# A change to a kernel

A Trainium2 kernel in raw Bass. Each change is traced through the code before it is run; then its result is given, and at the end why.

## The inputs

From the reference program:

~~~python
D_MODEL = 1024
BATCH = 1
SEQ = 256
DEPTH = 2
DEC_BATCH = 8
DEC_SEQ = 1
PAST_LEN = 1024
PAGE_SIZE = 128
BRANCH_W = D_MODEL // 2
HEAD_DIM = 64
ROPE_THETA = 500000.0
EPS = 1e-6
NEG = -1e30
FORCE = 1e9
Q_BLOCK = 128
HG_HEADS = 4
HG_K = BRANCH_W // HG_HEADS
HG_V = BRANCH_W // HG_HEADS
HG_CHUNK = 64
DSA_HEADS = BRANCH_W // HEAD_DIM
DSA_KV_HEADS = 2
IDX_HEADS = 8
IDX_DIM = 64
DSA_TOPK = 256
NSA_HEADS = BRANCH_W // HEAD_DIM
NSA_KV_HEADS = 2
CMP_BLOCK = 32
CMP_STRIDE = 16
CMP_HIDDEN = HEAD_DIM
SEL_BLOCK = 64
SEL_TOPN = 16
WINDOW = 512
DSA_KV_W = DSA_KV_HEADS * HEAD_DIM
NSA_KV_W = NSA_KV_HEADS * HEAD_DIM
IN_SPLITS = (
    HG_HEADS * HG_K, HG_HEADS * HG_K, HG_HEADS * HG_V, BRANCH_W,
    DSA_HEADS * HEAD_DIM, DSA_KV_W, DSA_KV_W, IDX_HEADS * IDX_DIM, IDX_DIM, IDX_HEADS, BRANCH_W,
    NSA_HEADS * HEAD_DIM, NSA_KV_W, NSA_KV_W, NSA_KV_W, NSA_KV_W, NSA_KV_W, NSA_KV_W, NSA_HEADS * 3, BRANCH_W,
    D_MODEL, D_MODEL, D_MODEL,
)
def setup_inputs(seed: int = 0) -> dict:
    key = jax.random.key(seed)
    ks = jax.random.split(key, 20)
    nrm = lambda k, shape, scale: scale * jax.random.normal(k, shape, jnp.float32)
    n_pages = PAST_LEN // PAGE_SIZE
    n_used = DEC_BATCH * n_pages
    n_phys = n_used + (n_used + 3) // 4
    page_table = jax.random.permutation(ks[2], n_phys)[:n_used].reshape(DEC_BATCH, n_pages).astype(jnp.int32)
    wc = min(WINDOW, PAST_LEN)
    return {
        'x_prompt': nrm(ks[0], (BATCH, SEQ, D_MODEL), 1.0),
        'x_sample': nrm(ks[1], (DEC_BATCH, DEC_SEQ, D_MODEL), 1.0),
        'cache_kv': nrm(ks[3], (DEPTH, n_phys, PAGE_SIZE, CACHE_W), 1.0),
        'page_table': page_table,
        'state_win': nrm(ks[4], (DEPTH, DEC_BATCH, wc, WIN_W), 1.0),
        'state_hgrn': nrm(ks[5], (DEPTH, DEC_BATCH, HG_HEADS, HG_K, HG_V), 0.3),
        'norm_g': 1.0 + nrm(ks[6], (DEPTH, D_MODEL), 0.02),
        'w_in': nrm(ks[7], (DEPTH, D_MODEL, IN_COLS), D_MODEL ** -0.5),
        'hgrn_lb_logits': nrm(ks[8], (DEPTH, HG_HEADS * HG_K), 0.5),
        'hgrn_onorm_g': 1.0 + nrm(ks[9], (DEPTH, HG_HEADS * HG_V), 0.02),
        'dsa_qk_norm_g': 1.0 + nrm(ks[10], (DEPTH, 2, HEAD_DIM), 0.02),
        'dsa_idx_k_norm_g': 1.0 + nrm(ks[11], (DEPTH, IDX_DIM), 0.02),
        'nsa_qk_norm_g': 1.0 + nrm(ks[12], (DEPTH, 4, HEAD_DIM), 0.02),
        'nsa_cmp_pe': nrm(ks[13], (DEPTH, 2, CMP_BLOCK, HEAD_DIM), 0.1),
        'nsa_cmp_w1': nrm(ks[14], (DEPTH, 2, CMP_BLOCK * HEAD_DIM, CMP_HIDDEN), (CMP_BLOCK * HEAD_DIM) ** -0.5),
        'nsa_cmp_b1': nrm(ks[15], (DEPTH, 2, CMP_HIDDEN), 0.01),
        'nsa_cmp_w2': nrm(ks[16], (DEPTH, 2, CMP_HIDDEN, HEAD_DIM), CMP_HIDDEN ** -0.5),
        'w_branch': nrm(ks[17], (DEPTH, 3, BRANCH_W, D_MODEL), BRANCH_W ** -0.5),
        'w_out': nrm(ks[18], (DEPTH, D_MODEL, D_MODEL), D_MODEL ** -0.5),
    }
def setup_inputs(seed=0):
    import zlib
    import numpy as np
    out = dict(_drawn_inputs(seed))
    spreads = {}
    factors = {'hgrn_onorm_g': 5.776,
     'dsa_qk_norm_g': 7.088,
     'dsa_idx_k_norm_g': 6.094,
     'nsa_qk_norm_g': 4.405,
     'nsa_cmp_pe': 5.228,
     'nsa_cmp_b1': 43.758}
    for name, (base, spread) in spreads.items():
        noise = np.random.default_rng([zlib.crc32(name.encode()), seed]).standard_normal(out[name].shape)
        drawn = base * np.exp(spread * noise) if base else spread * noise
        out[name] = jnp.asarray(drawn.astype(out[name].dtype))
    for name, factor in factors.items():
        out[name] = (out[name] * factor).astype(out[name].dtype)
    return out
~~~

## The kernel

This version passes the check below. Parts that the changes do not touch are left out, as marked.

~~~python
import numpy as np
import concourse.bass as bass
from concourse import mybir
from contextlib import ExitStack
F32 = mybir.dt.float32
I32 = mybir.dt.int32
ALU = mybir.AluOpType
ACT = mybir.ActivationFunctionType
AXX = mybir.AxisListType.X
D = 1024
LP = 256
NS = 8
LT = LP + NS
DEPTH = 2
# ... lines 15 to 18 left out
HD = 64
NH = 8
KD = D // 128
TOPK_P, TOPK_S = 64, 256
CB, CS = 32, 16
# ... lines 24 to 42 left out
NZ = 28
# ... lines 44 to 46 left out
SLABS = [
# ... lines 48 to 69 left out
FRONT = ["iq0", "iq1", "ikw", "dkv", "n1", "n2", "n3", "dq0", "ss k", "dq1", "nq0", "ss dq", "nq1"]
# ... lines 71 to 79 left out
SLAB_OF = {s[0]: s for s in SLABS}
# ... lines 81 to 100 left out
JOB_AT, LAST_JOB, NJOB = {}, {}, 0
# ... lines 102 to 173 left out
def hybrid_step(nc, x_prompt, x_sample, cache_kv, page_table, state_win, state_hgrn, norm_g, w_in,
# ... lines 175 to 178 left out
    with ctx:
        def sb(name, shape, dt=F32):
            return ctx.enter_context(nc.sbuf_tensor(name, shape, dt))
        def sem(name):
            return ctx.enter_context(nc.semaphore(name))
        ctx.enter_context(nc.allow_non_contiguous_dma(reason="gains and biases of a few hundred elements"))
        cst = sb("cst", [128, NCONST])
        xT = sb("xT", [128, KD, LT])
        hT = sb("hT", [128, KD, LT])
        slab = sb("slab", [128, NSLOT, 2048])
        w1 = sb("w1", [128, 2, ST, 128])
        w2 = sb("w2", [HD, 3, 128])
# ... lines 191 to 204 left out
        gx = sb("gx", [128, KD])
        gains = sb("gains", [128, 7])
        small_row = sb("small_row", [128, 128])
        gains_row, norm_row = small_row[64:71, 0:HD], small_row[32:32 + KD, :]
        pe_row = small_row[0:CB, :].rearrange("p (a d) -> p a d", a=2)
        gho = sb("gho", [128, 4])
        peT = sb("peT", [128, 2, CB])
        b1 = sb("b1", [128, 2])
# ... lines 213 to 219 left out
        epsb = sb("epsb", [128, 1])
# ... lines 221 to 223 left out
        def at(off, *shape, rows=128):
            n = int(np.prod(shape))
            assert off + n <= ARENA, (off, shape)
            v = arena[0:rows, off:off + n]
            if len(shape) == 2:
                v = v.rearrange("p (a b) -> p a b", a=shape[0])
            if len(shape) == 3:
                v = v.rearrange("p (a b c) -> p a b c", a=shape[0], b=shape[1])
            if len(shape) == 4:
                v = v.rearrange("p (a b c d) -> p a b c d", a=shape[0], b=shape[1], c=shape[2])
            return v
        Z = at(0, NZ, LT)
# ... lines 236 to 256 left out
        S = at(14112, NS, 4, 128)
# ... lines 258 to 306 left out
        idle = at(30400, LT)
# ... lines 308 to 313 stand in the diff
            return cst[0:rows, o:o + w]
        ident, head_ones, ones = K("ident"), K("head_ones"), K("ones")
        lvl = K("levels").rearrange("p (l t) -> p l t", l=8).bitcast(I32)
        causal = K("causal")
        ps = ctx.enter_context(nc.psum_tensor("ps", [128, 8, 512], F32))
        all_steps = []
        class Steps:
            def __init__(self, name, steps, lead=0):
                self.sem, self.steps, self.done, self.lead = sem(name), list(steps), 0, lead
                self.n = len(self.steps)
                all_steps.append(self)
            def __call__(self, r, step):
                return r * self.n + (self.steps.index(step) + 1 + self.lead * self.n)
            def before(self, r, step):
                assert self.lead
                return r * self.n + (self.steps.index(step) + 1)
            def mark(self, step):
                assert self.steps[self.done % len(self.steps)] == step, (step, self.steps, self.done)
# ... lines 332 to 338 stand in the diff
        page_in = [[sem(f"page_in{i}{e}") for e in range(2)] for i in range(4)]
        win_in, rows_out, hg_out, hs_out, y_out, win_out = ([sem(f"win_in{i}") for i in range(2)], sem("rows_out"), sem("hg_out"), sem("hs_out"), sem("y_out"),
                                                    sem("win_out"))
        init_done, windows = sem("init_done"), sem("windows")
        x_ready = sem("x_ready")
# ... lines 344 to 354 stand in the diff
        y_v = Steps("y_v", ["y 0", "y 1", "ys"])
        grp_a = Steps("grp_a", ["sq k", "rs k", "sq dq", "rs dq", "sq nq", "rs nq"])
# ... lines 357 to 409 left out
        seq_cols = slice(LP, LT)
# ... lines 411 to 461 left out
        def load_index_keys(engine, l, pair, pages):
            u = pair % 2
            engine.wait_ge(skey_p.sem, skey_p(l, f"T {pair - 2}") if pair >= 2 else skey_p.before(l, f"T {pair + 2}"))
# ... lines 465 to 469 left out
        def load_keys(engine, l, s, odd, pages):
            for k in range(4):
                u = s * 4 + k
                pg = page_rows(l, pages[s, 2 * k + odd])
                if s:
                    engine.wait_ge(pg_p.sem, pg_p(l, f"T {u - 4}"))
                    engine.wait_ge(pg_v.sem, pg_v(l, f"D {u - 4}"))
                engine.dma_start(kst[:, u % 4, odd, 0:128], pg[:, 0:128]).then_inc(page_in[u % 4][odd], 16)
                engine.dma_start(kst[:, u % 4, odd, 128:512], pg[:, 320:704]).then_inc(page_in[u % 4][odd], 16)
        def load_values(engine, l, s, odd, pages):
            for k in range(4):
                pg = page_rows(l, pages[s, 2 * k + odd])
                engine.dma_start(V[:, s, 2 * k + odd, :, :], key_and_selected(pg, 128)).then_inc(v_in[odd], 16)
        def first_keys(engine, l, odd, pages):
            engine.wait_ge(at_p.sem, at_p(l, "o 21"))
            load_keys(engine, l, 0, odd, pages)
            load_values(engine, l, 0, odd, pages)
# ... lines 487 to 511 stand in the diff
                    slot = SLOT_AT[name][0]
# ... lines 513 to 515 left out
                    if at_ >= NSLOT:
# ... lines 517 to 519 left out
                        if old in SLAB_OF:
                            sp.wait_ge(proj_ready, l * NJOB + LAST_JOB[old])
# ... lines 522 to 551 left out
                for h in range(4):
                    sp.dma_start(S[:, :, h, :], state_hgrn[l1, :, h].rearrange("a s k v -> k (a s) v")).then_inc(S_in, 16)
                for name in GATES[3:] + STREAM[len(SLABS):len(SLABS) + 3]:
                    send(name)
                for kv in range(2):
                    for k in range(2):
                        sp.dma_start(w1[:, kv, :, k * HD:k * HD + HD],
                                     nsa_cmp_w1[l, kv].rearrange("(k t q) c -> k q t c", k=2, t=ST)[k]).then_inc(w1_in, 16)
# ... lines 560 to 590 left out
                for a in range(2):
                    sp.wait_ge(spill_out[a], l * 16 + 16)
# ... lines 593 to 599 stand in the diff
                sp.wait_ge(y_a.sem, y_a(0, f"y {t}"))
                sp.wait_ge(y_v.sem, y_v(0, f"y {t}"))
                for i in range(2):
                    sp.dma_start(y_prompt[0, i * 128:i * 128 + 128, t * 512:t * 512 + 512], xr[:, i, t * 512:t * 512 + 512]).then_inc(y_out, 16)
            sp.wait_ge(y_v.sem, y_v(0, "ys"))
            sp.dma_start(y_sample.rearrange("s o d -> s (o d)"), xsr).then_inc(y_out, 16)
            sp.wait_ge(y_out, 80)
        @block.gpsimd
        def _(pool):
            nc.gpsimd.memset(w2[:, :, :], 0.0)
# ... lines 610 to 613 left out
            pool.drain().then_inc(init_done, 1)
            pool.wait_ge(pages_in, 16)
            pages = page_numbers(pool, 1)
            for l in range(DEPTH):
                l1 = bass.ds(l, 1)
# ... lines 619 to 625 left out
                for t in range(2):
                    pool.dma_start(one(p_rows[l1, 0, t * 128:t * 128 + 128, :]), row[:, t, :]).then_inc(rows_out, 16)
                    pool.dma_start(one(p_win[l1, 0, t * 128:t * 128 + 128, :]), wrow[:, t, :]).then_inc(rows_out, 16)
                pool.dma_start(one(s_rows[l1, :, 0, :]), row[0:NS, 2, :]).then_inc(rows_out, 16)
                pool.dma_start(one(s_win[l1, :, WIN - 1, :]), wrow[0:NS, 2, :]).then_inc(rows_out, 16)
                pool.dma_start(s_win[l1, :, 0:WIN - 1, :].rearrange("a s w c -> (a s) w c"),
                               state_win[l1, :, 1:WIN, :].rearrange("a s w c -> (a s) w c")).then_inc(win_out, 16)
                pool.wait_ge(hg_a.sem, hg_a(l, "sfin"))
                pool.dma_start(p_hgrn[l1, 0].rearrange("a h k v -> k (a h) v"), cb[:, :, 0:128]).then_inc(hg_out, 16)
                pool.wait_ge(hg_v.sem, hg_v(l, "sn 1"))
                pool.dma_start(s_hgrn[l1].rearrange("a s h k v -> k (a s) h v"), S[:, :, :, :]).then_inc(hs_out, 16)
# ... lines 637 to 674 left out
            pool.wait_ge(rows_out, DEPTH * 96)
            pool.wait_ge(win_out, DEPTH * 16)
            pool.wait_ge(hg_out, DEPTH * 16)
            pool.wait_ge(hs_out, DEPTH * 16)
        def is_T(job):
            return job[0] not in "VS"
        @block.tensor
        def _(pe):
            mm = nc.tensor.matmul
            def keep_busy(bank, n):
                for _ in range(n):
                    mm(ps[:, bank, 0:LT], idle[:, 0:128], idle, start=True, stop=True)
            pe.wait_ge(idle_set, 1)
            keep_busy(5, 9)
# ... lines 689 to 711 stand in the diff
                    slot, use, dmas = SLOT_AT[name]
                    v = slab_view(name)
                    pe.wait_ge(slab_in[slot], (l * SLOT_DMAS[slot] + dmas) * 16)
                    jobs = SLAB_OF[name][2]
                    for j, job in enumerate(jobs):
# ... lines 717 to 728 stand in the diff
                        elif job[0] == "S":
                            heads = [slab_view(f"hi{i // 2}")[:, :, 128 * (i % 2):128 * (i % 2) + 128] for i in range(4)]
                            for k in range(KD):
                                for i in range(4):
                                    last = mm(ps[eight[i], n % 2, 0:128], hT[:, k, seq_cols], heads[i][:, k, :], start=(k == 0), stop=(k == KD - 1))
                            last.then_inc(proj_ready, 1)
                        else:
                            o, width = job[2], job[3]
# ... lines 737 to 740 left out
                            last.then_inc(proj_ready, 1)
                            if job[1] == "hv":
                                continue
                            pe.wait_ge(proj_free, l * NJOB + (n + 2))
                            for k in range(KD):
                                last = mm(ps[0:NS, (n + 1) % 2, 0:width], hT[:, k, seq_cols], v[:, k, o:o + width],
                                          start=(k == 0), stop=(k == KD - 1))
                            last.then_inc(proj_ready, 1)
                def group(step):
                    name = step[3:]
                    z, n, _, _ = GROUPS[name]
# ... lines 752 to 758 stand in the diff
                    last.then_inc(grp_p.sem, grp_p.mark(f"ss {name}"))
                for name in FRONT:
                    if name in SLAB_OF:
# ... lines 762 to 922 left out
                def outer(i):
                    for h in range(4):
                        last = mm(ps[:, (2, 3, 6, 7)[h], :], HK[eight[h], :], VD[eight[h], 4 * i:4 * i + 4, :], start=True, stop=True)
                    last.then_inc(hg_p.sem, hg_p.mark(f"kv {i}"))
# ... lines 927 to 929 left out
                nc.tensor.transpose(ps[:, 4, all4], od[all4], ident[all4, all4]).then_inc(hg_p.sem, hg_p.mark("odT"))
# ... lines 931 to 933 left out
                pe.wait_ge(hg_a.sem, hg_a(l, "sq"))
# ... lines 935 to 983 left out
                pe.wait_ge(w1_in, l * 64 + 64)
                for kv in range(2):
                    for t in range(ST):
                        last = mm(ps[:, kv, 0:2 * NPB + 2], w1[:, kv, t, :], XP[:, kv, t, :], start=(t == 0), stop=(t == ST - 1))
                    last.then_inc(cp_p.sem, cp_p.mark(f"h {kv}"))
# ... lines 989 to 994 stand in the diff
                pe.wait_ge(cp_a.sem, cp_a(l, "hid 1"))
                for g in range(2):
                    last = mm(ps[0:NCP, 5, g * HD:(g + 1) * HD], hidP[:, 1, g * NPB:g * NPB + NCP], w2[:, 2, 0:HD], start=True, stop=True)
# ... lines 998 to 1000 left out
                for t in range(2):
                    for h in (0, 4, 1, 5, 2, 6, 3, 7):
                        r, j = halves[h // 4], h % 4
                        last = mm(ps[:, 4 + 2 * (h // 4) + t, j * NCP:j * NCP + NCP], Z[r, Z_NQ + j, t * 128:t * 128 + 128], ckP[r, 0:NCP], start=True, stop=True)
# ... lines 1005 to 1049 left out
                def compress(s, part):
# ... lines 1051 to 1054 left out
                    kv = part // 2
# ... lines 1056 to 1108 left out
                nc.tensor.transpose(ps[0:NCS, 4, 0:ROWS], sc4[0:ROWS, 0:NCS], ident[0:ROWS, 0:ROWS]).then_inc(dc_p.sem, dc_p.mark("t cmp"))
# ... lines 1110 to 1126 left out
                nc.tensor.transpose(ps[0:NS, 4, 384:448], dr[0:ROWS, 32:32 + NS], ident[0:ROWS, 0:ROWS]).then_inc(dc_p.sem, dc_p.mark("PT"))
# ... lines 1128 to 1148 left out
                pe.wait_ge(dc_v.sem, dc_v(l, "scaled"))
# ... lines 1150 to 1167 left out
                                last = mm(ps[:, d % 4, 0:LT], v[:, j, dd * 128:dd * 128 + 128], Y[:, a, j, :], start=(j == 0), stop=(j == 3))
                            last.then_inc(ga_p.sem, ga_p.mark(f"b {a} {d}"))
# ... lines 1170 to 1176 stand in the diff
                    last.then_inc(y_p.sem, y_p.mark(f"y {k}"))
# ... lines 1178 to 1184 stand in the diff
                    if ends and d >= 2:
# ... lines 1186 to 1198 stand in the diff
        IW_SCALE = NH ** -0.5 * HD ** -0.5
        taken = float(np.float32(TAKEN))
        @block.scalar
        def _(act):
            A = nc.scalar.activation
            def copy(out, in_, scale=1.0):
                return A(out, in_, ACT.Copy, scale=scale)
            def silu_gates(a):
                y = Y[:, a].rearrange("p a j t -> p (a j t)")
# ... lines 1208 to 1222 stand in the diff
                def evacuate(name, only=None):
                    for j, job in enumerate(SLAB_OF[name][2]):
                        if only not in (None, j):
                            continue
                        n = JOB_AT[name, j]
                        act.wait_ge(proj_ready, l * NJOB + (n + 1))
                        src = ps[0:min(job[3], 128), n % 2, 0:LT]
                        if job[0] == "F":
                            A(fT[:, job[1], :], src, ACT.Sigmoid)
                            A(kT[:, job[1], :], src, ACT.Sigmoid, scale=-1.0).then_inc(proj_free, 1)
                            continue
                        if job[0] == "S":
                            for i in range(4):
                                last = copy(HVs[eight[i], :], ps[eight[i], n % 2, 0:128])
                            last.then_inc(proj_free, 1)
                            continue
                        if name == "ikw":
# ... lines 1240 to 1243 left out
                            copy(Z[0:56, Z_IW, :], ps[HD:120, n % 2, 0:LT]).then_inc(proj_free, 1)
                            continue
                        if job[0] == "Y":
                            copy(Y[:, job[1] // 4, job[1] % 4, :], src).then_inc(proj_free, 1)
                            continue
                        if job[1] in SQUARES and job[0] == "T":
                            b, i, group = SQUARES[job[1]]
                            copy(Z[:, job[1], :], src)
                            A(SQ[b][:, i, :], src, ACT.Square).then_inc(proj_free, 1)
                            if job[1] == (Z_NWK if group == "k" else GROUPS[group][0] + 3):
                                act.drain().then_inc(grp_a.sem, grp_a.mark(f"sq {group}"))
                            continue
                        if job[0] == "T":
                            A(Z[0:job[3], job[1], :], src, ACT.Silu if name[:2] == "hq" else ACT.Copy).then_inc(proj_free, 1)
                            continue
                        dst = {"rows": row, "win": wrow, "hv": HV}[job[1]]
                        w, o = job[3], job[4]
                        copy(dst[:, 0:2, o:o + w], ps[:, n % 2, :].rearrange("p (t c) -> p t c", t=2)[:, :, 0:w]).then_inc(proj_free, 1)
                        if job[1] == "hv":
                            continue
                        act.wait_ge(proj_ready, l * NJOB + (n + 2))
                        copy(dst[0:NS, 2, o:o + w], ps[0:NS, (n + 1) % 2, 0:w]).then_inc(proj_free, 1)
                def roots(name):
                    n = GROUPS[name][1]
                    act.wait_ge(grp_p.sem, grp_p(l, f"ss {name}"))
                    act.wait_ge(grp_v.sem, grp_v(l, f"zr {BEFORE[name]}"))
# ... lines 1270 to 1276 stand in the diff
                        roots(name[3:])
# ... lines 1278 to 1281 left out
                for t in range(3):
                    n = 128 if t < 2 else NS
                    b = 2 + 2 * t
                    copy(row[0:n, t, 0:448], ps[0:n, b, 0:448])
                    copy(row[0:n, t, 448:832], ps[0:n, b + 1, 0:384])
# ... lines 1287 to 1290 left out
                copy(iwP, ps[:, 2, 0:2 * NH].rearrange("p (t h) -> p t h", t=2), IW_SCALE).then_inc(pidx_a.sem, pidx_a.mark("iw"))
# ... lines 1292 to 1296 left out
                def relus(n):
# ... lines 1298 to 1300 left out
                    A(RL[:, n % 2, :], ps[:, 4 + n % 2, 0:384], ACT.Relu).then_inc(pidx_a.sem, pidx_a.mark(f"relu {n}"))
# ... lines 1302 to 1320 left out
                A(D_, fT[:, :, 0:LP], ACT.Ln).then_inc(hg_a.sem, hg_a.mark("ln"))
# ... lines 1322 to 1325 left out
                A(E_, E_, ACT.Exp).then_inc(hg_a.sem, hg_a.mark("e 0"))
                evacuate("hi1", 0)
                act.wait_ge(skey_p.sem, skey_p(l, "dot 3"))
                A(RI, ps[:, 6, :], ACT.Relu).then_inc(sidx_a.sem, sidx_a.mark("relu"))
# ... lines 1330 to 1332 left out
                def take(bank, func=ACT.Copy):
                    n = next(mixes)
                    act.wait_ge(mx_p.sem, mx_p(l, f"m {n}"))
                    A(mix_at[n], ps[:, bank, 0:LT], func).then_inc(mx_a.sem, mx_a.mark(f"m {n}"))
                for i in range(1, 9):
                    act.wait_ge(hg_v.sem, hg_v(l, f"d {i}"))
                    A(DE[i % 2], DE[i % 2], ACT.Exp).then_inc(hg_a.sem, hg_a.mark(f"e {i}"))
                    evacuate(*next(gates))
                act.wait_ge(hg_p.sem, hg_p(l, "a 7"))
                copy(AT[:, 2, :, :], ps[:, 6, :].rearrange("p (h t) -> p h t", h=4)).then_inc(hg_a.sem, hg_a.mark("far"))
# ... lines 1343 to 1349 left out
                copy(M_[:, 1, :].rearrange("p (b c) -> p b c", b=2), ps[:, 2:4, :]).then_inc(hg_a.sem, hg_a.mark("kfT"))
                act.wait_ge(hg_p.sem, hg_p(l, "kd"))
                copy(HK[all4], ps[all4, 5, 0:128]).then_inc(hg_a.sem, hg_a.mark("kd"))
                evacuate(*next(gates))
                act.wait_ge(hg_p.sem, hg_p(l, "sfin"))
                copy(cb[:, :, 0:128], ps[:, 4, :].rearrange("p (h v) -> p h v", h=4)).then_inc(hg_a.sem, hg_a.mark("sfin"))
# ... lines 1356 to 1359 left out
                copy(od[all4], ps[all4, 5, 128:256]).then_inc(hg_a.sem, hg_a.mark("od"))
                act.wait_ge(hg_p.sem, hg_p(l, "odT"))
                copy(HO[:, :, seq_cols], ps[:, 4, 0:128].rearrange("p (h s) -> p h s", h=4)[:, :, 0:NS]).then_inc(hg_a.sem, hg_a.mark("odT"))
                act.drain()
                A(HSQ, HO.rearrange("p h t -> p (h t)"), ACT.Square).then_inc(hg_a.sem, hg_a.mark("sq"))
# ... lines 1365 to 1430 left out
                def shift(s):
                    act.wait_ge(dc_p.sem, dc_p(l, f"h {s}"))
                    copy(hbd, ps[HD:128, 6 + s % 2, 0:256].rearrange("p (x n) -> p x n", x=4)[:, :, 1:]).then_inc(dc_a.sem, dc_a.mark(f"hb {s}"))
                def hidden(s):
                    act.wait_ge(dc_v.sem, dc_v(l, f"sum {s}"))
# ... lines 1436 to 1438 left out
                def take_compressed(s):
                    act.wait_ge(dc_p.sem, dc_p(l, f"w {s}"))
                    copy(ckd[:, s, :], ps[:, 6 + s % 2, 256:256 + NCS])
                    copy(CV[0:NCS, s, :], ps[0:NCS, 6 + s % 2, 320:448]).then_inc(dc_a.sem, dc_a.mark(f"c {s}"))
# ... lines 1443 to 1477 left out
                copy(PTc[0:NCS, :], ps[0:NCS, 4, 0:ROWS]).then_inc(dc_a.sem, dc_a.mark("t cmp"))
# ... lines 1479 to 1493 left out
                for a in range(3):
# ... lines 1495 to 1499 left out
                    A(x, x, ACT.Sigmoid).then_inc(ga_a.sem, ga_a.mark(f"sg {a}"))
                take(3, ACT.Sigmoid)
                take(5, ACT.Sigmoid)
            for t in range(2):
                act.wait_ge(y_p.sem, y_p(0, f"y {4 * t + 3}"))
                copy(xr[:, 0, t * 512:t * 512 + 512], ps[:, 4 + t, :]).then_inc(y_a.sem, y_a.mark(f"y {t}"))
        @block.vector
        def _(ve):
            TT, TS, STT, TC = nc.vector.tensor_tensor, nc.vector.tensor_scalar, nc.vector.scalar_tensor_tensor, nc.vector.tensor_copy
# ... lines 1509 to 1513 left out
            ve.memset(epsb[:, :], EPS)
            ve.memset(lbl[:, DEPTH, :], 0.0)
# ... lines 1516 to 1518 left out
            ve.memset(tkv[:, :], 0.0)
# ... lines 1520 to 1536 stand in the diff
                RED(st[:, 0:4], lbl[:, 0:DEPTH, :].rearrange("p l h -> p h l"), AXX, ALU.max)
                ve.drain()
                TT(lbl[:, 0:DEPTH, :], lbl[:, 0:DEPTH, :], st[:, 0:4].unsqueeze(1).to_broadcast([128, DEPTH, 4]), ALU.subtract).then_inc(lb_v, 1)
                ve.wait_ge(lb_a, 1)
                RED(st[:, 0:4], lbl[:, 0:DEPTH, :].rearrange("p l h -> p h l"), AXX, ALU.add)
                ve.drain()
                nc.vector.reciprocal(st[:, 4:8], st[:, 0:4])
                ve.drain()
# ... lines 1545 to 1554 stand in the diff
                    z, n, normed, cols = GROUPS[name]
                    x = Z[:, z:z + n, :]
                    if normed:
                        ve.wait_ge(grp_a.sem, grp_a(l, f"rs {name}"))
                        for i in range(n):
# ... lines 1560 to 1567 stand in the diff
                    TT(T2[:, 0:n, :], T2[:, 0:n, :], sinb(n), ALU.mult)
                    ve.drain()
# ... lines 1570 to 1574 left out
                for g, h in enumerate(halves):
                    hh = slice(4 * g, 4 * g + 4)
# ... lines 1577 to 1690 left out
                def sort_pairs():
                    r, x, o = slice(0, 64 + NS), sorted_, pairs_
                    d = NQ // 2
                    while d:
                        xs, os = (v[r].rearrange("p (n z d) -> p n z d", z=2, d=d) for v in (x, o))
# ... lines 1696 to 1767 left out
                TT(FQ[:, :, 0:ROWS:NS + 1], Z[:, Z_HQ:Z_HQ + 4, seq_cols], fT[:, :, seq_cols], ALU.mult).then_inc(hg_v.sem, hg_v.mark("fq"))
                TT(VD[all4], HVs[all4].unsqueeze(1).to_broadcast([96 + NS, NS, 128]),
                   K("own_32")[all4].unsqueeze(2).to_broadcast([96 + NS, NS, 128]), ALU.mult).then_inc(hg_v.sem, hg_v.mark("vd"))
# ... lines 1771 to 1775 left out
                for i in range(2):
                    ve.wait_ge(hg_p.sem, hg_p(l, f"kv {i}"))
# ... lines 1778 to 1801 left out
                def normalised(a):
                    for t, g in GH:
# ... lines 1804 to 1808 left out
                        TT(x, x, st[:, 16 + c:20 + c].unsqueeze(2).to_broadcast([128, 4, n]), ALU.mult)
# ... lines 1810 to 1815 stand in the diff
                ve.drain()
# ... lines 1817 to 1827 left out
                for kv in range(2):
                    ve.wait_ge(cp_a.sem, cp_a(l, f"hb {kv}"))
                    TT(hS[:, kv, 0:2 * NPB + 1], ps[0:HD, kv, 0:2 * NPB + 1], hB[:, kv, 1:2 * NPB + 2], ALU.add)
                    ve.drain()
                    TT(hbias[0:HD, kv:kv + 1], hS[:, kv, 2 * NPB:2 * NPB + 1], b1[0:HD, kv:kv + 1], ALU.add)\
                        .then_inc(cp_v.sem, cp_v.mark(f"sum {kv}"))
# ... lines 1834 to 1843 left out
                TT(scb, scb, st[:, 0:16].unsqueeze(2).to_broadcast([128, 16, NCP]), ALU.subtract).then_inc(cp_v.sem, cp_v.mark("s"))
# ... lines 1845 to 1876 left out
                def join(s):
                    ve.wait_ge(dc_a.sem, dc_a(l, f"hb {s}"))
                    TT(hsd, ps[0:HD, 6 + s % 2, 0:256].rearrange("p (x n) -> p x n", x=4)[:, :, 0:NCS], hbd, ALU.add).then_inc(dc_v.sem, dc_v.mark(f"sum {s}"))
                for w in range(NU):
# ... lines 1881 to 1891 left out
                    last.then_inc(pg_v.sem, pg_v.mark(f"D {w}"))
# ... lines 1893 to 1934 left out
                TS(c4, c4, c40, None, ALU.mult).then_inc(dc_v.sem, dc_v.mark("n cmp"))
# ... lines 1936 to 1941 left out
                TC(d17, ps[lo, 3, 0:NSEL]).then_inc(dc_v.sem, dc_v.mark("imp"))
# ... lines 1943 to 1977 left out
                ve.drain().then_inc(dc_v.sem, dc_v.mark("scaled"))
# ... lines 1979 to 2007 left out
                        ve.drain().then_inc(ga_v.sem, ga_v.mark(f"b {a} {d}"))
# ... lines 2009 to 2016 stand in the diff
                        TC(xr[:, 1, t * 512:t * 512 + 512], ps[:, 6 + t, :]).then_inc(y_v.sem, y_v.mark(f"y {t}"))
                    ve.wait_ge(y_p.sem, y_p(0, "ys"))
                    TC(xsr.rearrange("p (b c) -> p b c", b=2), ps[0:NS, 0:2, :]).then_inc(y_v.sem, y_v.mark("ys"))
                TT(lb[:, :], lb[:, :], lbl[:, bass.ds(l + 1, 1), :].rearrange("p a h -> p (a h)"), ALU.add)
                ve.drain()
                TS(lb1[:, :], lb[:, :], -1.0, 1.0, ALU.mult, ALU.add)
# ... lines 2023 to 2048 left out
~~~

## The check

Each version is built for the chip and then run in the instruction-level simulator with its race detector on. The run must end, and the outputs must be finite and agree with the reference within bounds. A version can fail by a data race, a semaphore race, a deadlock, NaN or inf, wrong values, a read of memory that it has not written, or a refusal by the build. The simulator fills memory that was never written with NaN and refuses most reads of bytes that still belong to an earlier tile.

## Change 1, to the kernel above

~~~diff
--- before.py
+++ after.py
@@ -308,6 +308,7 @@
         xr = at(24000, 2, D)
         xsr = at(26048, D)[0:NS]
         SQX = at(18208, KD, LT)
+        XG = at(10656, KD, LT)
         rstd = at(23500, LT)
         def K(name, rows=128):
             o, w = CONST[name]
@@ -332,7 +333,7 @@
                 self.done += 1
                 return 1
         consts_in, x_in, pages_in, small_in = sem("consts_in"), sem("x_in"), sem("pages_in"), sem("small_in")
-        w1_in = sem("w1_in")
+        w1_in, rest_in = sem("w1_in"), sem("rest_in")
         S_in, gsel_in, v_in = sem("S_in"), sem("gsel_in"), [sem(f"v_in{i}") for i in range(2)]
         slab_in = [sem(f"slab_in{i}") for i in range(NSLOT)]
         ik_in = [[sem(f"ik_in{u}{i}") for i in range(2)] for u in range(2)]
@@ -344,11 +345,15 @@
         first_in, lb_in = sem("first_in"), sem("lb_in")
         idle_set = sem("idle_set")
         nx_p = Steps("nx_p", [f"xT {k}" for k in range(KD)])
+        small_v = Steps("small_v", ["small"])
+        x0_a = Steps("x0_a", [f"x {k}" for k in range(KD)])
         nx_v = Steps("nx_v", [f"x {k}" for k in range(KD)])
         lb_v, lb_a = sem("lb_v"), sem("lb_a")
         proj_ready, proj_free = sem("proj_ready"), sem("proj_free")
         norm_a = Steps("norm_a", [f"sq {k}" for k in range(KD)] + ["rstd"])
-        norm_v = Steps("norm_v", ["small"] + [f"hT {k}" for k in range(KD)])
+        norm_v = Steps("norm_v", ["sum"] + [f"hT {k}" for k in range(KD)])
+        xg_v = Steps("xg_v", [f"g {k}" for k in range(KD)])
+        iq_v = Steps("iq_v", [f"q {n}" for n in range(4)])
         norm_p = Steps("norm_p", ["small", "sum"])
         y_p = Steps("y_p", [f"y {k}" for k in range(KD)] + ["ys"])
         y_a = Steps("y_a", ["y 0", "y 1"])
@@ -487,25 +492,23 @@
         def window_values(engine, l, s):
             sw = state_win[l, s].rearrange("(t p) c -> p t c", t=4)
             engine.dma_start(Vw[:, s, :, :], sw[:, :, 128:256]).then_inc(v_in[1], 16)
+        def small_loads(engine, l):
+            l1 = bass.ds(l, 1)
+            engine.dma_start(norm_row, norm_g[l1, :].rearrange("a (k p) -> (a k) p", k=KD)).then_inc(small_in, 16)
+            engine.dma_start(gains_row[0:2, :], dsa_qk_norm_g[l1].rearrange("a g d -> (a g) d")).then_inc(small_in, 16)
+            engine.dma_start(gains_row[2:3, :], dsa_idx_k_norm_g[l1]).then_inc(small_in, 16)
+            engine.dma_start(gains_row[3:7, :], nsa_qk_norm_g[l1].rearrange("a g d -> (a g) d")).then_inc(small_in, 16)
+            engine.dma_start(pe_row, nsa_cmp_pe[l1].rearrange("a k s d -> s (a k) d")).then_inc(small_in, 16)
+            engine.dma_start(gho[:, :], hgrn_onorm_g[l1, :].rearrange("a (h v) -> v (a h)", h=4)).then_inc(rest_in, 16)
+            engine.dma_start(b1[0:HD, :], nsa_cmp_b1[l1].rearrange("a k d -> d (a k)")).then_inc(rest_in, 16)
+            for i, (kv, c) in enumerate(((0, 0), (0, HD), (1, 0))):
+                engine.dma_start(w2[:, i, c:c + HD], nsa_cmp_w2[l, kv]).then_inc(rest_in, 16)
         @block.sync
         def _(sp):
             sp.dma_start(cst[:, 0:NFIRST], const[:, 0:NFIRST]).then_inc(first_in, 16)
             for t in range(2):
                 sp.dma_start(xr[:, t, :], x_prompt[0, t * 128:t * 128 + 128]).then_inc(x_in, 16)
             sp.dma_start(xsr, x_sample.rearrange("s o d -> s (o d)")).then_inc(x_in, 16)
-            def small_loads(l):
-                l1 = bass.ds(l, 1)
-                sp.dma_start(norm_row, norm_g[l1, :].rearrange("a (k p) -> (a k) p", k=KD)).then_inc(small_in, 16)
-                sp.dma_start(gho[:, :], hgrn_onorm_g[l1, :].rearrange("a (h v) -> v (a h)", h=4)).then_inc(small_in, 16)
-                sp.dma_start(gains_row[0:2, :], dsa_qk_norm_g[l1].rearrange("a g d -> (a g) d")).then_inc(small_in, 16)
-                sp.dma_start(gains_row[2:3, :], dsa_idx_k_norm_g[l1]).then_inc(small_in, 16)
-                sp.dma_start(gains_row[3:7, :], nsa_qk_norm_g[l1].rearrange("a g d -> (a g) d")).then_inc(small_in, 16)
-                sp.dma_start(pe_row, nsa_cmp_pe[l1].rearrange("a k s d -> s (a k) d")).then_inc(small_in, 16)
-                sp.dma_start(b1[0:HD, :], nsa_cmp_b1[l1].rearrange("a k d -> d (a k)")).then_inc(small_in, 16)
-                for i, (kv, c) in enumerate(((0, 0), (0, HD), (1, 0))):
-                    sp.dma_start(w2[:, i, c:c + HD], nsa_cmp_w2[l, kv]).then_inc(small_in, 16)
-            sp.wait_ge(init_done, 2)
-            small_loads(0)
             for l in range(DEPTH):
                 l1 = bass.ds(l, 1)
                 def send(name):
@@ -593,7 +596,7 @@
                     sp.wait_ge(dx_p.sem, dx_p(l, "x 0"))
                     sp.dma_start(sig[a], spill[a]).then_inc(back_in[a], 16)
                 if l + 1 < DEPTH:
-                    small_loads(l + 1)
+                    small_loads(sp, l + 1)
                 for name in STREAM[STREAM.index("b10"):]:
                     send(name)
             for t in range(2):
@@ -689,23 +692,20 @@
             pe.wait_ge(first_in, 16)
             pe.wait_ge(init_done, 2)
             def small_transposes(l):
-                pe.wait_ge(small_in, l * 160 + 160)
-                nc.tensor.transpose(ps[:, 7, 0:71], small_row[0:71, :], ident[0:71, 0:71]).then_inc(norm_p.sem, norm_p.mark("small"))
-            def sum_squares(l, k):
-                pe.wait_ge(norm_a.sem, norm_a(l, f"sq {k}"))
-                last = mm(ps[:, 6, 0:LT], ones, SQX[:, k, :], start=(k == 0), stop=(k == KD - 1))
-                if k == KD - 1:
-                    last.then_inc(norm_p.sem, norm_p.mark("sum"))
+                pe.wait_ge(small_in, l * 80 + 80)
+                nc.tensor.transpose(ps[:, 7, 384:455], small_row[0:71, :], ident[0:71, 0:71]).then_inc(norm_p.sem, norm_p.mark("small"))
+            def sum_squares(l):
+                pe.wait_ge(norm_v.sem, norm_v(l, "sum"))
+                mm(ps[:, 7, 0:LT], ones, SQX[:, 0, :], start=True, stop=True).then_inc(norm_p.sem, norm_p.mark("sum"))
+            small_transposes(0)
             pe.wait_ge(x_in, 48)
             for k in range(KD):
                 c = slice(k * 128, k * 128 + 128)
+                if k == KD - 1:
+                    pe.wait_ge(small_v.sem, small_v(0, "small"))
                 for t in range(2):
                     nc.tensor.transpose(ps[:, k, t * 128:t * 128 + 128], xr[:, t, c], ident)
                 nc.tensor.transpose(ps[:, k, LP:LT], xsr[:, c], ident[0:NS, 0:NS]).then_inc(nx_p.sem, nx_p.mark(f"xT {k}"))
-            pe.wait_ge(nx_v.sem, nx_v(0, f"x {KD - 1}"))
-            small_transposes(0)
-            for k in range(KD):
-                sum_squares(0, k)
             pe.sem_inc(skey_p.sem, skey_p.n)
             for l in range(DEPTH):
                 def project(name, only=None):
@@ -717,12 +717,25 @@
                         if only not in (None, j):
                             continue
                         n = JOB_AT[name, j]
+                        if n < 4:
+                            if l == 0:
+                                pe.wait_ge(x0_a.sem, x0_a(0, f"x {n}"))
+                            else:
+                                pe.wait_ge(nx_v.sem, nx_v(l - 1, f"x {4 + n}"))
+                            for k in range(KD):
+                                if n == 0:
+                                    pe.wait_ge(xg_v.sem, xg_v(l, f"g {k}"))
+                                if n == 1 and k == 3:
+                                    sum_squares(l)
+                                last = mm(ps[:, n, 0:LT], v[:, k, job[2]:job[2] + 128], XG[:, k, :], start=(k == 0), stop=(k == KD - 1))
+                            last.then_inc(proj_ready, 1)
+                            continue
+                        if n in (4, 5):
+                            pe.wait_ge(iq_v.sem, iq_v(l, f"q {n - 4}"))
                         pe.wait_ge(proj_free, l * NJOB + (n + 1))
                         if is_T(job):
                             for k in range(KD):
-                                if n == 0:
-                                    if k == 0:
-                                        keep_busy(5, 7)
+                                if n == 4:
                                     pe.wait_ge(norm_v.sem, norm_v(l, f"hT {k}"))
                                 last = mm(ps[0:job[3], n % 2, 0:LT], v[:, k, job[2]:job[2] + job[3]], hT[:, k, :], start=(k == 0), stop=(k == KD - 1))
                             last.then_inc(proj_ready, 1)
@@ -752,7 +765,8 @@
                     pe.wait_ge(grp_a.sem, grp_a(l, f"sq {name}"))
                     if name != "k":
                         pe.wait_ge(grp_a.sem, grp_a(l, f"rs {BEFORE[name]}"))
-                    elif l == 0:
+                    else:
+                        pe.wait_ge(iq_v.sem, iq_v(l, "q 3"))
                         pe.wait_ge(consts_in, 16)
                     for i in range(n):
                         last = mm(ps[:, 2 + i, 0:LT], head_ones, SQ[SQUARES[z][0]][:, i, :], start=True, stop=True)
@@ -989,6 +1003,7 @@
                 mix(2)
                 pe.wait_ge(at_v.sem, at_v(l, "ev 21"))
                 pe.wait_ge(cp_a.sem, cp_a(l, "hid 0"))
+                pe.wait_ge(rest_in, l * 80 + 80)
                 for g in range(2):
                     last = mm(ps[:, 4, 0:NCP], w2[:, g, :], hidP[:, 0, g * NPB:g * NPB + NCP], start=(g == 0), stop=(g == 1))
                 last.then_inc(cp_p.sem, cp_p.mark("out 0"))
@@ -1170,7 +1185,7 @@
                 pe.wait_ge(ga_v.sem, ga_v(l, "b 2 7"))
                 ends = l == DEPTH - 1
                 def rows_again(k):
-                    pe.wait_ge(nx_v.sem, nx_v(l + 1, f"x {k}"))
+                    pe.wait_ge(nx_v.sem, nx_v(l, f"x {k}"))
                     c = slice((k % 4) * 128, (k % 4) * 128 + 128)
                     for t in range(2):
                         last = nc.tensor.transpose(ps[:, 4 + 2 * t + k // 4, c], xT[:, k, t * 128:t * 128 + 128], ident)
@@ -1178,7 +1193,7 @@
                 for d in range(KD):
                     v = arrived(f"o{d // 2}")
                     if d >= 4:
-                        pe.wait_ge(nx_v.sem, nx_v(l + 1, f"x {d - 4}"))
+                        pe.wait_ge(nx_v.sem, nx_v(l, f"x {d - 4}"))
                     for k in range(KD):
                         last = mm(ps[:, d % 4, 0:LT], v[:, k, (d % 2) * 128:(d % 2) * 128 + 128], mT[:, k, :], start=(k == 0), stop=(k == KD - 1))
                     last.then_inc(ga_p.sem, ga_p.mark(f"o {d}"))
@@ -1186,13 +1201,9 @@
                         rows_again(d - 2)
                     if not ends and d == 1:
                         small_transposes(l + 1)
-                    if not ends and d >= 2:
-                        sum_squares(l + 1, d - 2)
-                for k in (KD - 2, KD - 1):
-                    if ends:
-                        rows_again(k)
-                    else:
-                        sum_squares(l + 1, k)
+                if ends:
+                    rows_again(KD - 2)
+                    rows_again(KD - 1)
             for k in range(KD):
                 last = nc.tensor.transpose(ps[0:NS, k // 4, (k % 4) * 128:(k % 4) * 128 + 128], xT[:, k, seq_cols], ident)
             last.then_inc(y_p.sem, y_p.mark("ys"))
@@ -1208,15 +1219,23 @@
                 A(y, y, ACT.Silu)
             act.sem_inc(proj_free, 2)
             act.wait_ge(init_done, 2)
+            small_loads(nc.scalar, 0)
             for l in range(DEPTH):
                 A(spare[:, :], epsb[:, :], ACT.Ln)
+                if l == 0:
+                    for k in range(KD):
+                        act.wait_ge(nx_p.sem, nx_p(0, f"xT {k}"))
+                        copy(xT[:, k, :], ps[:, k, 0:LT]).then_inc(x0_a.sem, x0_a.mark(f"x {k}"))
+                    act.drain()
                 for k in range(KD):
-                    act.wait_ge(nx_v.sem, nx_v(l, f"x {k}"))
+                    if l:
+                        act.wait_ge(nx_v.sem, nx_v(l - 1, f"x {k}"))
                     A(SQX[:, k, :], xT[:, k, :], ACT.Square).then_inc(norm_a.sem, norm_a.mark(f"sq {k}"))
                 act.wait_ge(norm_p.sem, norm_p(l, "sum"))
-                A(rstd, ps[:, 6, 0:LT], ACT.Ln, scale=1.0 / D, bias=epsb[:, :])
+                A(rstd, ps[:, 7, 0:LT], ACT.Ln, scale=1.0 / D, bias=epsb[:, :])
                 act.drain()
                 A(rstd, rstd, ACT.Exp, scale=-0.5).then_inc(norm_a.sem, norm_a.mark("rstd"))
+                act.sem_inc(proj_free, 4)
                 if l == 0:
                     act.wait_ge(lb_v, 1)
                     A(lbl[:, 0:DEPTH, :], lbl[:, 0:DEPTH, :], ACT.Exp).then_inc(lb_a, 1)
@@ -1270,7 +1289,7 @@
                     A(T1[:, 0:n, :], ps[:, 2:2 + n, 0:LT], ACT.Ln, bias=epsb[:, :])
                     act.drain()
                     A(T1[:, 0:n, :], T1[:, 0:n, :], ACT.Exp, scale=-0.5).then_inc(grp_a.sem, grp_a.mark(f"rs {name}"))
-                for name in FRONT:
+                for name in FRONT[2:]:
                     if name in SLAB_OF:
                         evacuate(name)
                     elif name[:2] == "ss":
@@ -1520,17 +1539,23 @@
             for q, h in enumerate(quarter):
                 ve.memset(sgn[h, :], -1.0 if q in (1, 2) else 1.0)
             ve.drain().then_inc(init_done, 1)
-            for k in range(KD):
-                ve.wait_ge(nx_p.sem, nx_p(0, f"xT {k}"))
-                TC(xT[:, k, :], ps[:, k, 0:LT]).then_inc(nx_v.sem, nx_v.mark(f"x {k}"))
             def small(l):
                 ve.wait_ge(norm_p.sem, norm_p(l, "small"))
-                TC(gx[:, :], ps[:, 7, 32:32 + KD])
+                TC(gx[:, :], ps[:, 7, 416:416 + KD])
                 for h in halves:
-                    TC(gains[h, :], ps[0:HD, 7, 64:71])
+                    TC(gains[h, :], ps[0:HD, 7, 448:455])
                     for a, r in enumerate(halves):
-                        TC(peT[h, a, :], ps[r, 7, 0:CB])
-                ve.drain().then_inc(norm_v.sem, norm_v.mark("small"))
+                        TC(peT[h, a, :], ps[r, 7, 384:384 + CB])
+                ve.drain().then_inc(small_v.sem, small_v.mark("small"))
+            def weighted(l, k):
+                TS(XG[:, k, :], xT[:, k, :], gx[:, k:k + 1], None, ALU.mult).then_inc(xg_v.sem, xg_v.mark(f"g {k}"))
+            def square_added(l, k):
+                ve.wait_ge(norm_a.sem, norm_a(l, f"sq {k}"))
+                last = TT(SQX[:, 0, :], SQX[:, 0, :], SQX[:, k, :], ALU.add)
+                if k == KD - 1:
+                    last.then_inc(norm_v.sem, norm_v.mark("sum"))
+                else:
+                    ve.drain()
             def lower_bounds():
                 ve.wait_ge(lb_in, 32)
                 ve.wait_ge(consts_in, 16)
@@ -1545,10 +1570,24 @@
                 TT(lbl[:, 0:DEPTH, :], lbl[:, 0:DEPTH, :], st[:, 4:8].unsqueeze(1).to_broadcast([128, DEPTH, 4]), ALU.mult)
                 ve.drain().then_inc(x_ready, 1)
             small(0)
+            for k in range(KD):
+                ve.wait_ge(x0_a.sem, x0_a(0, f"x {k}"))
+                weighted(0, k)
+            for k in range(1, KD):
+                square_added(0, k)
             for l in range(DEPTH):
+                def scaled(n):
+                    name, j = ("iq0", "iq1")[n // 2], n % 2
+                    ve.wait_ge(proj_ready, l * NJOB + (n + 1))
+                    TT(Z[:, SLAB_OF[name][2][j][1], :], ps[:, n, 0:LT], rstd, ALU.mult).then_inc(iq_v.sem, iq_v.mark(f"q {n}"))
                 ve.wait_ge(norm_a.sem, norm_a(l, "rstd"))
+                scaled(0)
+                scaled(1)
                 for k in range(KD):
                     STT(hT[:, k, :], xT[:, k, :], gx[:, k:k + 1], rstd, ALU.mult, ALU.mult).then_inc(norm_v.sem, norm_v.mark(f"hT {k}"))
+                scaled(2)
+                scaled(3)
+                ve.drain()
                 if l == 0:
                     lower_bounds()
                 for name in ("iq", "k", "dq", "nq"):
@@ -1560,8 +1599,6 @@
                             c = cols[i]
                             STT(Z[:, z + i, :], Z[:, z + i, :], gains[:, c:c + 1], T1[:, i, :], ALU.mult, ALU.mult)
                         ve.drain()
-                    else:
-                        ve.wait_ge(proj_free, l * NJOB + JOB_AT["iq1", 1] + 3)
                     nc.vector.stream_shuffle(T2[:, 0:n, :], x, ROTATED)
                     TT(T1[:, 0:n, :], x, cosb(n), ALU.mult)
                     ve.drain()
@@ -1810,6 +1847,7 @@
                         ve.drain().then_inc(at_v.sem, at_v.mark(f"n {a}{t}{g}"))
                 masked(0, 0)
                 ve.wait_ge(hg_a.sem, hg_a(l, "rs"))
+                ve.wait_ge(rest_in, l * 80 + 80)
                 rs = HSQ.rearrange("p (h t) -> p h t", h=4)
                 for h in range(4):
                     STT(HO[:, h, :], HO[:, h, :], gho[:, h:h + 1], rs[:, h, :], ALU.mult, ALU.mult)
@@ -2009,8 +2047,15 @@
                 for d in range(KD):
                     ve.wait_ge(ga_p.sem, ga_p(l, f"o {d}"))
                     TT(xT[:, d, :], xT[:, d, :], ps[:, d % 4, 0:LT], ALU.add).then_inc(nx_v.sem, nx_v.mark(f"x {d}"))
-                    if d == 2 and l + 1 < DEPTH:
-                        small(l + 1)
+                    if l + 1 < DEPTH and d >= 2:
+                        if d == 2:
+                            small(l + 1)
+                        ve.drain()
+                        for k in range(3) if d == 2 else [d]:
+                            weighted(l + 1, k)
+                        square_added(l + 1, d - 1)
+                if l + 1 < DEPTH:
+                    square_added(l + 1, KD - 1)
                 if l == DEPTH - 1:
                     for t in range(2):
                         ve.wait_ge(y_p.sem, y_p(0, f"y {4 * t + 3}"))
~~~

### Trace

1. Hunks in order.
 - XG is a new arena view, columns 10656..12767.
 - rest_in, small_v, x0_a, xg_v and iq_v are new. "small" leaves norm_v and "sum" enters it.
 - small_loads takes an engine. It makes 5 DMAs on small_in and 5 on rest_in. Layer 0 goes out on the scalar queue, layer 1 on sync.
 - PE: the small transpose moves to bank 7 columns 384:455. One ones-matmul replaces eight. Jobs 0..3 use XG and banks 0..3. keep_busy(5, 7) goes.
 - nx_v indices drop by one layer.
 - Scalar: it copies banks to xT, reads bank 7 for rstd, adds 4 to proj_free and skips iq0 and iq1.
 - Vector: weighted, square_added and scaled are new, and two places read after new waits.

2. Load counts. norm_row, three gains loads and pe_row give 5*16 = 80, matching `small_in, l * 80 + 80`. gho, b1 and three w2 loads give 80, matching `rest_in, l * 80 + 80`. Scalar waits `init_done, 2` before issuing, so the w2 memset is finished. Is a reader left without a wait? gho is read right after Vector's new wait. b1 is read later on Vector. w2's first printed matmul stands after PE's new wait. The layer 1 loads keep their old place behind `dx_p(l, "x 0")`.

3. Small transpose. Row r lands in column 384+r: pe rows at 384..415, norm rows 32..39 at 416..423, gains rows 64..70 at 448..454. The three TC reads use exactly these. In layer 0 PE reaches k = 7 and waits small_v before it writes bank 7; Vector signals that after a drain. Banks 0..6 do not meet bank 7.

4. Layer 0 x path. PE increments nx_p for bank k, Scalar copies to xT and increments x0_a, and Vector waits x0_a before weighted. `act.drain()` separates Scalar's writes of xT from its Square reads. gx was drained in small. hT reads xT on Vector after all eight x0_a waits.

5. Could PE overwrite a bank that Scalar is reading? Job 0 waits x0_a "x 0", then g 0..g 7. g 7 follows x0_a "x 7", so all eight banks are read before job 1 and before `ps[:, 7, 0:LT]` is written. In layer 1 job n waits `nx_v(0, x 4+n)` = 5+n, the increment of Vector's last read of bank n. Bank 7 there holds the small transpose, whose reads precede "sum" on Vector.

6. Sum of squares. square_added(0, 1) waits sq 1, and Scalar is a strict FIFO, so sq 0 is finished too. Each add is followed by a drain except k = 7, which carries "sum". PE waits it at job 1, k = 3. That matmul targets bank 7, so the open accumulation in bank 1 keeps its bits; the Trainium skill's PSUM page bounds the clear to the written bank. ones was already read under first_in alone.

7. Mark order. norm_p goes small, sum, small, sum. norm_v goes sum, hT 0..7, then sum again at the end of layer 0. xg_v in layer 1: d = 2 marks g 0, 1, 2; d = 3..7 mark one each; total 8. nx_v now yields 8 per layer, so nx_v(0, x k) = k+1 on the first output stage and 9..16 on the second. rows_again(k) asks nx_v(1, x k), which agrees.

8. Is there a cycle at the layer boundary? Vector at d = 2 waits sq 1 of layer 1. Scalar needs nx_v 2, already given at d = 1, and no printed Scalar wait before it depends on Vector's later trips. PE goes on to o 3 with no wait on Vector; o 4 needs nx_v "x 0". At d = 7 Vector waits sq 7, given by nx_v 8. This moves forward.

9. Front cycle. Vector waits rstd, which needs the sum, which PE issues inside job 1 without any wait on rstd. Jobs 2 and 3 need only old nx_v or x0_a counts. scaled(2) and scaled(3) need proj_ready 3 and 4. PE then waits q 0, q 1 and the hT steps. No cycle.

10. proj_free. It starts at 2, and +4 makes 6. Job 4 asks 5, job 5 asks 6, job 6 asks 7, the evacuation of job 4. Layer totals are unchanged. The bank hazard that the early +4 could open is closed for banks 0 and 1 by `if n in (4, 5)`, and for banks 2 and 3 by `iq_v(l, "q 3")` in the k group. In layer 1 PE has already waited on almost all older increments, and Scalar passed its own sum wait before adding.

11. Rope for iq. The removed proj_free wait guarded Scalar's copies into Z. Vector now writes them itself, and `ve.drain()` follows scaled(3). cosb follows consts_in in lower_bounds. scaled takes one PSUM and one SBUF input, which is legal.

12. Removed waits before `pe.sem_inc(skey_p.sem, skey_p.n)`. PE used to wait nx_v x 7 and sq 7 there. Now the increment can run with the last xr transposes still in flight, since it is a sequencer action. It releases index-key loads. Do their targets overlap xr, SQX or XG? The staging address and the rest of that function are left out, and x_ready may gate it. Not shown.

13. XG in the arena. Z ends at 7392 and S starts at 14112, SQX at 18208, rstd at 23500, so no printed view overlaps. In layer 1 XG is written while PE reads mT; mT's place is left out. Vector writes to T1, T2 and Scalar evacuations of job 4 and later all follow PE's last XG read. rstd is read until q 3, while Scalar's job 4 evacuation can run earlier; it writes Z, which lies elsewhere in the printed part.

14. Arithmetic. (W^T(g x)) rstd equals W^T(g x rstd) up to fp32 rounding, a small shift for the index queries.

15. Weighing. No printed line yields a fault. The riskiest new access is PE's use of banks 0..3 by jobs 0..3 beside Vector's late reads; iq_v waits "q 0", "q 1" and "q 3" close it. What stays open is aliasing of XG and the earlier skey_p release, which would show as a data race. The forecast is a pass.

Verdict before the run: it passes the check (chance of passing: 74 in 100).

### Result

The version passed the check.

## Why change 1 passed

A near version failed with a data race:

~~~text
PsumBankConflict: PSUM bank conflict (core 0): Activation READ(ps) and the earlier DVE READ(ps) both use PSUM bank 4, partitions 0-31, and nothing orders them: the earlier instruction is DVE instruction #19 and engine Activation is only synchronized with DVE instructions through #11.
Prior Instruction I-10269 : DVE TensorTensor wait:S[nx_p]>=1 out=[dt.float32@arena_set+10912:[[30680, 128], [264, 8], [1, 8]]] in=[dt.float32@ps_set+2048:[[4096, 128], [1, 64]], dt.float32@gx_set:[[8, 128], [1, 8], [0, 8]]] op=AluOpType.mult 
[cut]
~~~

From that version to this one (the hunks that bear on the fault; 5 others are left out):

~~~diff
--- before.py
+++ after.py
@@ -346,5 +345,6 @@
         first_in, lb_in = sem("first_in"), sem("lb_in")
         idle_set = sem("idle_set")
-        nx_p = Steps("nx_p", ["xs"] + [f"xT {k}" for k in range(KD)])
+        nx_p = Steps("nx_p", [f"xT {k}" for k in range(KD)])
+        small_v = Steps("small_v", ["small"])
         x0_a = Steps("x0_a", [f"x {k}" for k in range(KD)])
         nx_v = Steps("nx_v", [f"x {k}" for k in range(KD)])
@@ -701,11 +701,10 @@
             pe.wait_ge(x_in, 48)
             for k in range(KD):
-                last = nc.tensor.transpose(ps[:, 4, k * NS:k * NS + NS], xsr[:, k * 128:k * 128 + 128], ident[0:NS, 0:NS])
-            last.then_inc(nx_p.sem, nx_p.mark("xs"))
-            for k in range(KD):
+                c = slice(k * 128, k * 128 + 128)
+                if k == KD - 1:
+                    pe.wait_ge(small_v.sem, small_v(0, "small"))
                 for t in range(2):
-                    o = (k % 2) * LP + t * 128
-                    last = nc.tensor.transpose(ps[:, k // 2, o:o + 128], xr[:, t, k * 128:k * 128 + 128], ident)
-                last.then_inc(nx_p.sem, nx_p.mark(f"xT {k}"))
+                    nc.tensor.transpose(ps[:, k, t * 128:t * 128 + 128], xr[:, t, c], ident)
+                nc.tensor.transpose(ps[:, k, LP:LT], xsr[:, c], ident[0:NS, 0:NS]).then_inc(nx_p.sem, nx_p.mark(f"xT {k}"))
             pe.sem_inc(skey_p.sem, skey_p.n)
             for l in range(DEPTH):
@@ -1223,12 +1224,10 @@
                 A(spare[:, :], epsb[:, :], ACT.Ln)
                 if l == 0:
-                    act.wait_ge(nx_p.sem, nx_p(0, "xs"))
-                    copy(xT[:, :, seq_cols], ps[:, 4, 0:KD * NS].rearrange("p (k s) -> p k s", k=KD))
+                    for k in range(KD):
+                        act.wait_ge(nx_p.sem, nx_p(0, f"xT {k}"))
+                        copy(xT[:, k, :], ps[:, k, 0:LT]).then_inc(x0_a.sem, x0_a.mark(f"x {k}"))
+                    act.drain()
                 for k in range(KD):
-                    if l == 0:
-                        act.wait_ge(nx_p.sem, nx_p(0, f"xT {k}"))
-                        copy(xT[:, k, 0:LP], ps[:, k // 2, (k % 2) * LP:(k % 2) * LP + LP]).then_inc(x0_a.sem, x0_a.mark(f"x {k}"))
-                        act.drain()
-                    else:
+                    if l:
                         act.wait_ge(nx_v.sem, nx_v(l - 1, f"x {k}"))
                     A(SQX[:, k, :], xT[:, k, :], ACT.Square).then_inc(norm_a.sem, norm_a.mark(f"sq {k}"))
@@ -1572,10 +1571,7 @@
                 ve.drain().then_inc(x_ready, 1)
             small(0)
-            ve.wait_ge(nx_p.sem, nx_p(0, "xs"))
-            TT(XG[:, :, seq_cols], ps[:, 4, 0:KD * NS].rearrange("p (k s) -> p k s", k=KD), gx[:, :].unsqueeze(2).to_broadcast([128, KD, NS]), ALU.mult)
             for k in range(KD):
-                ve.wait_ge(nx_p.sem, nx_p(0, f"xT {k}"))
-                TS(XG[:, k, 0:LP], ps[:, k // 2, (k % 2) * LP:(k % 2) * LP + LP], gx[:, k:k + 1], None, ALU.mult)\
-                    .then_inc(xg_v.sem, xg_v.mark(f"g {k}"))
+                ve.wait_ge(x0_a.sem, x0_a(0, f"x {k}"))
+                weighted(0, k)
             for k in range(1, KD):
                 square_added(0, k)
~~~

At start-up the riskiest place is who reads the transposed x banks in PSUM. Here only Scalar does: it waits on `nx_p(0, f"xT {k}")`, then runs `copy(xT[:, k, :], ps[:, k, 0:LT])` and increments `x0_a`. Vector waits on `x0_a(0, f"x {k}")`, and `weighted(0, k)` reads `xT` in SBUF. PE's job 0 writes bank 0 after `x0_a(0, "x 0")`. Job 1, and the sum in bank 7, follow `g 7`, which follows Scalar's last copy.

The near version put the sample columns of all eight blocks in bank 4. Both Scalar's `copy(xT[:, :, seq_cols], ps[:, 4, 0:KD * NS]...)` and Vector's TT into `XG[:, :, seq_cols]` waited only for `nx_p` "xs". The message prints the TT: `ps_set+2048` is 4*512, 64 is KD*NS, and `arena_set+10912` is 10656+256. The Activation side is named only as a READ of bank 4, so that copy is likely.

The rule comes from the message: two engines on one bank and partitions 0-31 need an order, even when both read. The Trainium skill's PSUM page agrees, measuring ScalarE-read with VectorE-read as a collision. Bank separation in the small transpose also holds: block 7 waits on `small_v` before it reuses bank 7.

The trace in hindsight. The forecast was right. Steps 4 and 5 decided it by following nx_p to x0_a to xg_v, but the trace never named the read-against-read hazard; step 15 put the main risk in the later banks 0..3.

Step 8 is false: "At d = 7 Vector waits sq 7". The call is `square_added(l + 1, d - 1)`, so it waits sq 6; sq 7 is waited on after the loop.

Step 9 is false: jobs 2 and 3 "need only old nx_v or x0_a counts". `project` also waits on `slab_in[slot]`.

Step 10's "almost all older increments" is a guess. Steps 12 and 13 rested on left-out lines: the index-key staging and mT. The pass shows no reported fault from the early `skey_p` release or XG's placement in the simulator; on a chip, not run.

To carry over. When a PSUM evacuation is split or moved between Scalar and Vector, list every reader of each bank and 32-partition quadrant and find the wait that orders each pair across the two engines, reads against reads included. Letting one engine read the bank and the other take the SBUF copy behind its semaphore supplies that order.
